# A change to a kernel

A Trainium2 kernel in Tile. Each change is traced through the code before it is run; then its result is given, and at the end why.

## The inputs

From the reference program:

~~~python
D_MODEL = 1024
BATCH = 1
SEQ = 512
DEPTH = 2
DEC_BATCH = 1
DEC_SEQ = 32
PAST_LEN = 128
CHUNK = 64
N_MEM = 256
BRANCH = 2 * D_MODEL
MIX_W = 3 * D_MODEL // 2
MEM_W = D_MODEL // 2
MEM_HEADS = 4
MEM_HD = MEM_W // MEM_HEADS
RW_HD = 64
RW_HEADS = MIX_W // RW_HD
LORA = 64
RW_PROJ = 3 * MIX_W + 2 * LORA
RW_IN = RW_PROJ + MEM_W + BRANCH
DF_HD = 64
DF_HEADS = MIX_W // (2 * DF_HD)
DF_VD = 2 * DF_HD
DF_IN = 3 * MIX_W + MEM_W + BRANCH
Q_BLOCK = 128
N_RWKV = (DEPTH + 1) // 2
N_DIFF = DEPTH // 2
EPS = 1e-6
GN_EPS = 64e-5
NEG_INF = -1e30
kernel_name = 'hybrid_rwkv7_diffattn_stream_step'
~~~

The reference program's inputs, by name, type and shape:

~~~text
x_prompt: float32 [1, 512, 1024]
mem_prompt: float32 [1, 256, 1024]
x_sample: float32 [1, 32, 1024]
state_rwkv: float32 [1, 1, 24, 64, 64]
state_shift: float32 [1, 1, 4736]
cache_k: float32 [1, 1, 128, 12, 128]
cache_v: float32 [1, 1, 128, 12, 128]
cache_mem_k: float32 [2, 1, 256, 4, 128]
cache_mem_v: float32 [2, 1, 256, 4, 128]
norm_w: float32 [2, 1024]
mem_norm_w: float32 [2, 1024]
w_mem_k: float32 [2, 1024, 512]
w_mem_v: float32 [2, 1024, 512]
w_out: float32 [2, 2048, 1024]
final_norm_w: float32 [1024]
rw_in: float32 [1, 1024, 7296]
rw_mu: float32 [1, 4736]
rw_w0: float32 [1, 1536]
rw_w_up: float32 [1, 64, 1536]
rw_a0: float32 [1, 1536]
rw_a_up: float32 [1, 64, 1536]
rw_k_k: float32 [1, 1536]
rw_k_a: float32 [1, 1536]
rw_r_k: float32 [1, 24, 64]
rw_ln_w: float32 [1, 1536]
rw_ln_b: float32 [1, 1536]
df_in: float32 [1, 1024, 7168]
df_lq1: float32 [1, 64]
df_lk1: float32 [1, 64]
df_lq2: float32 [1, 64]
df_lk2: float32 [1, 64]
df_subln: float32 [1, 128]
~~~

## The kernel

This version passes the check below. Parts that the changes do not touch are left out, as marked.

~~~python
import math
from contextlib import ExitStack
from itertools import chain, islice
import concourse.bass as bass
import concourse.tile as tile
from concourse import mybir
from concourse.masks import make_identity
F32 = mybir.dt.float32
F32R = mybir.dt.float32r
BF16 = mybir.dt.bfloat16
I32 = mybir.dt.int32
AF = mybir.ActivationFunctionType
ALU = mybir.AluOpType
AX = mybir.AxisListType
P = 128
D = 1024
KT = D // P
TP = 512
TS = 32
T = TP + TS
TH = T // 2
NS = 16
MIXW = 1536
NPAIR = MIXW // P
NMEM = 256
MH = 4
RW_PROJ = 3 * MIXW + 128
NPROJ = RW_PROJ // P
EPS = 1e-6
# ... lines 30 to 36 left out
HNB = 3
NGATED = 4
MADE = 6
HOP, MAIN = 0.27, 0.126
HOPV = (0.0, 0.57, 0.29)
LATER = 0.75
FULL = ("full", 0, 0, 0)
PLAN = [
# ... lines 45 to 67 left out
MEMPE = 4.8
SHIFTED, KEPT = 13, 24
# ... lines 70 to 76 left out
FILL0 = [4, 4, 4, 4, 2, 6, 2, 2, 2, 6, 2, 18, 4, 4, 2, 2, 0, 8, 12, 4, 8, 14, 10, 6, 14, 2, 0, 2, 2, 2, 2, 2, 2]
FILL1 = [6, 14, 8, 4, 2, 4, 2, 2, 2, 8, 0, 10, 0, 2, 8, 8, 6, 4, 6, 6, 8, 18, 12, 8, 10, 0, 0, 0, 0, 4]
FILL2 = [4, 6, 6, 6, 2, 2, 0, 4, 0, 6, 2, 6, 4, 6]
# ... lines 80 to 85 stand in the diff
CW = 9 * 65
CU = 8 * 65 + 33
ZW = 9 * P
class Queue:
    def __init__(self, trunk, engine):
        self.trunk, self.engine, self.last = trunk, engine, None
# ... lines 92 to 94 left out
class Trunk:
    def __init__(self, ctx, tc, a, outs):
        self.ctx, self.tc, self.nc, self.a, self.o = ctx, tc, tc.nc, a, outs
    def pool(self, name, bufs, space=None, ctx=None, side=None):
        kw = {"reuse_waits": "tile", "side": side} if space is None else {"space": space}
        return (ctx or self.ctx).enter_context(self.tc.tile_pool(name=name, bufs=bufs, **kw))
    def order(self, later, first):
        self.tc.add_manual_dep(later.ins, first.ins.name, mybir.DependencyInfo(
            mybir.DependencyClass.NoSync, mybir.DependencyReason.DATA), reason="order")
    def tie(self, queue, ins):
        if self.ordered:
            if queue.last is not None:
# ... lines 107 to 115 stand in the diff
        self.ve.tensor_tensor(t[:], t[:], x, ALU.mult)
        self.ve.scalar_tensor_tensor(y, t[:], 1.5 * f, y, ALU.add, ALU.mult)
        self.ve.tensor_tensor(t[:], y, y, ALU.mult)
        self.ve.tensor_tensor(t[:], t[:], x, ALU.mult)
        self.ve.scalar_tensor_tensor(t[:], t[:], -10.0 / 3.0 * f ** 2, t[:], ALU.add, ALU.mult)
        self.ve.scalar_tensor_tensor(y, t[:], 5.0 * f ** 4, y, ALU.add, ALU.mult)
    def params(self, p, name, rows, queue=None):
        t = p.tile([P, P], F32, name=name)
        r0 = 0
        for src, n in rows:
            (queue or self.se).dma_start(t[r0 : r0 + n, :], src)
            r0 += n
        return t, r0
    def columns(self, par, name, pool=None, tag="m"):
        src, n = par
        out = self.c.tile([P, n], F32, name=name)
        ps = (pool or self.psm).tile([P, 512], F32, tag=tag, name="ps_par")
# ... lines 133 to 182 left out
        for c0, n, base in ((0, 4, 0), (4, 1, -2)):
# ... lines 184 to 221 left out
    def pads(self, t):
        for c0 in (1024 + 32, 1024 + 96):
            self.nc.gpsimd.memset(t[:, c0 : c0 + 32], 0.0)
    def load(self, src, c0):
        h = KT // 2
# ... lines 227 to 233 stand in the diff
        if self.made:
            return self.made.pop(0)
        w, todo = self.split(self.early.pop(0) if self.early else self.load(src, c0))
        for fn, _ in todo:
            fn()
# ... lines 239 to 249 stand in the diff
        lo = self.wp.tile([P, KT, P], F32R, tag="wlo", name="wlo", bufs=2)
        todo = []
        for q in range(2):
            k = slice(q * KT // 2, (q + 1) * KT // 2)
            todo.append((lambda k=k, q=q: self.ae.copy(hi[:, k], raw[q][:]), 0.0))
            todo.append((lambda k=k, q=q: self.ve.tensor_tensor(lo[:, k], raw[q][:], hi[:, k].bitcast(F32), ALU.subtract),
                         LATER))
        return (hi, lo), todo
    def put_off(self, fn, us=0.0):
        self.later.append((fn, us))
        return fn
    def until(self, fn):
        while any(f is fn for f, _ in self.later):
            self.later.pop(0)[0]()
    def some(self, room):
        us, self.place_no = 0.0, self.place_no + 1
        if len(self.later) > 4:
            room = LATER
        if self.later and 0 < self.later[0][1] <= room and self.place_no > self.acted + 1:
            fn, us = self.later.pop(0)
# ... lines 270 to 274 left out
    def gemm(self, blocks, xs, evac, cols=T, parts=2):
# ... lines 276 to 347 left out
            self.ident = self.c.tile([P, P], F32, name="ident")
            make_identity(self.nc, self.ident[:])
            self.ones = self.c.tile([P, P], F32, name="ones")
            self.nc.gpsimd.memset(self.ones[:], 1.0)
            ss, rs = p.tile([P, 7], F32, name="ss"), self.c.tile([P, 7], F32, name="rs")
# ... lines 353 to 400 left out
            def turned(k):
                ps = ps_t[k] = self.psc.tile([P, 512], F32, tag="c", name="ps_t")
                for i in range(4):
                    self.te.transpose(ps[:, i * P : i * P + P], xp[i][:, k * P : k * P + P], self.ident[:])
            def normed(k):
                ps, hv, c = ps_t.pop(k), self.hh[:, k, :TP], self.nw[0][:, k : k + 1]
                self.ae.activation(hv, ps[:], AF.Copy, scale=c)
                self.ve.scalar_tensor_tensor(self.hl[:, k, :TP], ps[:], c, hv.bitcast(F32), ALU.mult, ALU.subtract)
# ... lines 409 to 489 left out
        mh, ml = self.mem_tiles()
# ... lines 491 to 495 left out
    def shifted(self, j, tag, bufs, w=None):
        p = self.rp
        raw = self.raw0[0]
        self.raw0.reverse()
        made = {}
# ... lines 501 to 510 left out
        def add():
            out = made["out"]
            self.ve.scalar_tensor_tensor(out[:], raw[:, :T], self.mu[:, j : j + 1], out[:], ALU.mult, ALU.add)
# ... lines 514 to 549 left out
        nc, p, pr = self.nc, self.rp, st["pr"]
# ... lines 551 to 557 left out
        sq = p.tile([P, T], F32, tag="tmp", name="sq", bufs=2)
# ... lines 559 to 577 left out
        def turned(q, s, dst, bias):
            h = slice(s * TH, s * TH + TH)
            ps = self.psm.tile([P, 512], F32, tag="m", name="ps_wa")
            self.te.matmul(ps[:, :TH], uh[:, q, :], self.lora[q][:, h], start=True, stop=False)
            self.te.matmul(ps[:, :TH], uz[:, q, :], self.lora[q][:, h], start=False, stop=True)
            self.ae.activation(dst[:, h], ps[:, :TH], AF.Tanh, bias=col(bias), scale=0.5)
# ... lines 584 to 635 left out
        for q, c0, n in ((0, 0, TP), (1, TP, TS)):
# ... lines 637 to 710 left out
        ps = self.psm.tile([P, 512], F32, tag="m", name="ps_bts")
# ... lines 712 to 780 left out
        rows = [(slice(64, 96), slice(96, 128)), (slice(0, 32), slice(32, 64))]
# ... lines 782 to 786 left out
        ps = self.psx.tile([P, 512], F32, tag="x", name="ps_w1")
# ... lines 788 to 794 left out
        ps = self.psx.tile([P, 512], F32, tag="x", name="ps_w2")
# ... lines 796 to 801 left out
    def place(self, st, c):
# ... lines 803 to 805 left out
        A = [at[:, e, f, c // 2] if c < 8 else ats[:, f] for f in (1 - e, e)]
# ... lines 807 to 832 left out
        ps = self.psc.tile([P, 4, P], F32, tag="c", name="ps_c")
# ... lines 834 to 855 left out
        nc, pr = self.nc, st["pr"]
# ... lines 857 to 862 left out
    def rw_sample(self, st):
        nc, p, pr = self.nc, self.rb2, st["pr"]
# ... lines 865 to 868 left out
        ps = self.psm.tile([P, 4, P], F32, tag="m", name="ps_si")
        self.te.transpose(ps[:, 0, :], sl[:], self.ident[:])
        S = p.tile([P, P], F32, tag="ssi", name="ssi", bufs=1)
# ... lines 872 to 876 left out
        nc, pr, yt = self.nc, st["pr"], st["yt"]
        yield
        ps = self.psx.tile([P, 4, P], F32, tag="x", name="ps_yc")
# ... lines 880 to 897 left out
    def shift_out(self):
        ps = self.psm.tile([P, 512], F32, tag="m", name="ps_sh")
        so = self.ma.tile([2 * NPROJ, P], F32, name="sho")
# ... lines 901 to 904 left out
    def state_out(self, S, dst):
        nc, p = self.nc, self.rk0
        ps = self.psm.tile([P, 4, P], F32, tag="m", name="ps_so")
        self.te.transpose(ps[:, 0, :], S[:], self.ident[:])
        so = p.tile([P, 64], F32, tag="so", name="so", bufs=1)
# ... lines 910 to 913 left out
    def gate_evac(self, n):
        nc = self.nc
        sg = self.sg[n % SGB]
        def evac(ps, v):
# ... lines 918 to 921 left out
            done.append(self.put_off(gated, 0.43))
# ... lines 923 to 928 left out
    def gate(self, src, c0):
        self.gates += 1
        sg, _, evac = self.gate_evac(self.gates)
        self.proj(src, c0, evac)
        return sg
    def dest(self, g, sg):
# ... lines 935 to 941 stand in the diff
        nc, p, pr = self.nc, self.rk0, st["pr"]
        yt, bv = st["yt"], st["bv"]
        y = yt[:].rearrange("p i (h v) -> p (i h) v", h=2)
        s = p.tile([P, 10], F32, tag="gs", name="gs", bufs=1)
# ... lines 946 to 949 left out
        self.ve.tensor_tensor(y, y, s[:].unsqueeze(2).to_broadcast(sh), ALU.subtract)
        yield
        sq = p.tile([P, 10, 64], F32, tag="gsq", name="gsq", bufs=1)
        self.ae.activation(sq[:], y, AF.Square)
# ... lines 954 to 959 left out
        for q, c0, n in ((0, 0, TP), (1, TP, TS)):
# ... lines 961 to 979 left out
    def mem_again(self, mh, ml):
        p, w, mo = self.mp, self.mnw[1], [None] * KT
        yield
        for k in range(KT + 2):
            if k <= KT:
                t = p.tile([P, NMEM], F32, tag="memo", name="mo", bufs=2)
                self.se.dma_start(t[:], self.mscr[k // 2][:, k % 2, :] if k < KT else self.rscr[:])
                if k < KT:
                    mo[k] = t
                else:
                    self.rsb = t
            if 0 < k <= KT:
                j = k - 1
                self.ae.activation(mh[:, j, :], mo[j][:], AF.Copy, scale=w[:, j : j + 1])
            if k > 1:
                j = k - 2
                self.ve.scalar_tensor_tensor(ml[:, j, :], mo[j][:], w[:, j : j + 1], mh[:, j, :].bitcast(F32),
                                             ALU.mult, ALU.subtract)
            yield
# ... lines 999 to 1004 left out
        ps = ps_pool.tile([P, 512], F32, tag=ps_tag, name="ps_mkt")
# ... lines 1006 to 1024 left out
        src, out = self.mem_source(i, kind)
        last = None
# ... lines 1027 to 1039 left out
        ps = self.psg.tile([P, 512], F32, tag="g", name="ps_g")
# ... lines 1041 to 1050 left out
    def softmax(self, ps, n, p, pt=None):
        nc = self.nc
        maps, rows = len(ps), ps[0].shape[0]
        nm = p.tile([P, 2], F32, tag="snm", name="snm", bufs=3)
        rs = p.tile([P, 2], F32, tag="srs", name="srs", bufs=3)
# ... lines 1056 to 1063 left out
    def query_evac(self, p, bufs=1):
        q = p.tile([P, T], F32, tag="mq", name="mq", bufs=bufs)
        return q, lambda ps, v: self.ae.mul(q[:, v], ps, P ** -0.5)
    def mem_steps(self, st, i, h, p, two):
# ... lines 1068 to 1083 left out
        ps = self.psm.tile([P, 512], F32, tag="m", name="ps_ck")
# ... lines 1085 to 1087 left out
        groups, made = ((0, 1), (2, 3), (4,)), []
        def scores(tiles):
# ... lines 1090 to 1097 left out
            rs = p.tile([P, 2], F32, tag="mrs", name="mrs", bufs=2)
# ... lines 1099 to 1103 left out
        def weighted():
            tiles, pt, rs = made[-1]
# ... lines 1106 to 1108 left out
        def turned(tiles, pt, _):
            k = len(tiles)
            ps = self.psm.tile([P, 512], F32, tag="m", name="ps_mt2")
            for j in range(2):
                for u in range(k):
                    c = (j * k + u) * P
                    self.te.transpose(ps[:, c : c + P], pt[:, u, j * P : j * P + P], self.ident[:])
            c, d = tiles[0] * P, P - TS if tiles[0] == 4 else 0
            self.ae.copy(pT[:, :, c : c + k * P - d], ps[:, : 2 * k * P].rearrange("p (j c) -> p j c", j=2)[:, :, d:])
# ... lines 1118 to 1132 left out
        turned(*made[1])
        yield
        turned(*made[2])
# ... lines 1136 to 1138 left out
        pool, tag = (self.psm, "m") if self.ordered else (self.psg, "g")
        for c0, n, val in ((0, TP, mv), (TP, TS, cv)):
            po = pool.tile([P, 512], F32, tag=tag, name="ps_mo")
            for j in range(2):
                self.te.matmul(po[:, :n], val[:, j, :], pT[:, j, c0 : c0 + n], start=j == 0, stop=j == 1)
# ... lines 1144 to 1156 stand in the diff
        (self.nc.gpsimd if g % 2 and self.o1 else self.ve).tensor_tensor(lo[:], t, hi[:].bitcast(F32), ALU.subtract)
        return hi, lo
    def put_split(self, tiles):
# ... lines 1160 to 1172 stand in the diff
                came.append((g, self.fetch(p, g)))
        def ahead(n):
            for _ in range(n):
                fetch()
                if came:
                    g, t = came.pop(0)
                    o[g] = self.gated(g, *t)
# ... lines 1180 to 1241 stand in the diff
        tc = self.tc
        self.o1 = None
        self.oscr = [self.dp.tile([P, KT, T], F32, name=f"oscr{q}") for q in range(2)]
        mctx, rctx = ExitStack(), self.rctx
        with ExitStack() as ctx:
            cpool = self.pool("rwc", 1, ctx=mctx, side="right")
            ca, ma = (ctx.enter_context(ExitStack()) for _ in range(2))
# ... lines 1249 to 1267 left out
            def go(kind, pr):
                if kind == "rsq":
                    self.rsqrt(self.r20[:], self.q20[:], self.rk0, "nt")
                elif 0 <= pr < NPAIR:
                    if kind in ("inv", "back", "at"):
                        {"inv": self.rw_invert, "back": self.rw_back, "at": self.rw_at}[kind](sts[pr])
                        return
                    if (kind, pr) not in run:
                        it = run[kind, pr] = self.rw_prep(sts[pr], rkv[pr]) if kind == "prep" else make[kind](sts[pr])
                        next(it)
                    next(run[kind, pr], None)
            blocks, each = [], [0] * NPAIR
            def add(pr, src, c0, make):
                blocks.append((src, c0, make))
                if pr is not None:
                    each[pr] += 6 * KT
# ... lines 1284 to 1298 left out
            def add_mems(i, kind, hl):
                src, out = self.mem_source(i, kind)
# ... lines 1301 to 1304 left out
            mems, came, made = [{} for _ in range(MH)], [], {}
# ... lines 1306 to 1312 left out
            for pr in range(10):
# ... lines 1314 to 1319 left out
                if pr + 3 < NPAIR:
# ... lines 1321 to 1328 left out
            add_query(10, 2)
            mem_gate(11, 2)
            add_query(11, 3)
# ... lines 1332 to 1342 stand in the diff
                    wt, todo = wt
# ... lines 1344 to 1354 stand in the diff
            main = stream()
            def fill(n, each=6):
                while n > 0:
                    for _ in range(min(n, each)):
                        next(main)
# ... lines 1360 to 1362 left out
            for k, n in enumerate(FILL0):
                go("prep", 0)
                if k == 3:
                    go("rsq", 0)
# ... lines 1367 to 1378 left out
            self.zr.append(self.rb2.tile([P, ZW], F32, name="zr2"))
# ... lines 1380 to 1384 left out
            self.at.append(self.rb2.tile([P, 2, 2, 4, 2, 64], F32, name="at2"))
# ... lines 1386 to 1399 left out
            for pr in range(NPAIR):
                mplan = MPLAN.get(pr, ())
                kept = KEPT if pr + 3 == NPAIR else 0
                took = [HOP + sum(us for x in y for kind, d, us, _ in x if 0 <= pr + d < NPAIR) for y in PLAN]
                load = [HOPV[k % 3] + sum(us for x in y for kind, d, _, us in x if 0 <= pr + d < NPAIR) for k, y in enumerate(PLAN)]
# ... lines 1405 to 1446 left out
                if pr + 3 == NPAIR:
                    for _ in range(3):
                        go("prep", pr + 2)
                        fill(KEPT // 3)
                    while self.later:
                        self.later.pop(0)[0]()
                    ca.close()
                    early = self.pool("wo0e", 1, ctx=mctx, side="right")
                    self.ma = self.pool("mem0a", 1, ctx=ma, side="right")
            go("out", NPAIR - 1)
            fill(6)
            next(mit[3], None)
            fill(6)
            ma.close()
# ... lines 1461 to 1539 stand in the diff
        self.kctx.close()
    def blocks1(self):
        w = self.a["df_in"][0]
        cols = []
        for hg in range(3):
            for h in range(4 * hg, 4 * hg + 4):
                cols += [MIXW + h * P, h * P, 2 * MIXW + h * P]
            g = [3 * MIXW + 512 + h * P for h in range(4 * hg, 4 * hg + 4)]
            if hg < 2:
# ... lines 1549 to 1561 stand in the diff
                self.dfp = p = self.pool("df", 1, ctx=c2)
                m1 = c2.enter_context(ExitStack())
                mp = self.pool("mem1a", 1, ctx=m1, side="right")
# ... lines 1565 to 1569 left out
                for t in self.kz:
                    for m in range(2):
                        r = slice(64 - 64 * m, P - 64 * m)
                        nc.gpsimd.memset(t[r, m, :].bitcast(F32), 0.0)
                pe, early = [], iter(order[:MADE])
                def aside():
                    if pe:
                        made.update({g: self.gated(g, *self.fetch(pe[0], g)) for g in islice(early, 2)})
                def free():
                    m1.close()
                    pe.append(self.pool("wo1e", 1, ctx=ctx, side="right"))
                self.groups(w, p, mp, nlam, aside, free)
# ... lines 1582 to 1640 stand in the diff
        pieces, steps = list(pieces), self.steps(self.weights(w, c0), evac)
        for i in range(6 * KT):
            while pieces and pieces[0][0] <= i:
# ... lines 1644 to 1649 stand in the diff
        late = []
        for hg in range(3):
            gr = self.diff_group(hg, p)
            heads = [self.diff_head(gr, j, p, nlam) for j in range(4)]
            sgs, fins, prev = [], [], None
            step = lambda it, *at: [(i, lambda: next(it, None)) for i in at]
            def gate(c0, pieces):
                self.gates += 1
                sg, _, evac = self.gate_evac(self.gates)
                self.block(w, 3 * MIXW + 512 + c0, evac, pieces)
                return sg
            for j, (parts, it) in enumerate(heads):
                h = 4 * hg + j
# ... lines 1663 to 1677 left out
            end = self.diff_end(gr, nlam)
# ... lines 1679 to 1700 left out
            self.block(w, 3 * MIXW + st1["c"], query(st1), step(m0, 4, 14, 14) + step(m1, 20) + step(m0, 28, 40))
            sgs.append(gate(g0 + 3 * P, [fin(2, 10)] + step(m1, 22, 22, 36, 36)))
            sg0 = gate(MIXW + st0["c"], [fin(3, 10)])
            st0["gate"] = lambda sg0=sg0: sg0
            sg1 = gate(MIXW + st1["c"], step(m0, 8) + step(m1, 16, 26, 26, 38))
            st1["gate"] = lambda sg1=sg1: sg1
            late = step(m1, 8, 22)
# ... lines 1708 to 1710 left out
        return st, it
    def diff_group(self, hg, p):
        a, gr = self.a, {"hg": hg, "on": []}
# ... lines 1714 to 1720 stand in the diff
    def cached(self, gr, n):
        h = 4 * gr["hg"]
        self.se.dma_start(gr["c" + n][:], self.a["cache_" + n][0, 0, :, h : h + 4])
    def diff_head(self, gr, j, p, nlam):
        h, o = 4 * gr["hg"] + j, self.o
        st, rows = {}, [slice(0, 64), slice(64, P)]
        def parts():
# ... lines 1728 to 1739 left out
            def queries(ps, c):
                for m in range(2):
                    hi = qp[rows[m], m, c]
# ... lines 1743 to 1748 left out
        def turned(x, n):
            t = p.tile([P, 4, P], F32, tag="kt" if n == 4 else "vt", name="kt" if n == 4 else "vt", bufs=n - 3)
            ps = self.psm.tile([P, 512], F32, tag="m", name="ps_kv")
            for i in range(4):
                self.te.transpose(ps[:, i * P : i * P + P], x[:, i * P : i * P + P], self.ident[:])
            self.ae.copy(t[:], ps[:].rearrange("p (j c) -> p j c", j=4))
            self.se.dma_start(o[n][0, 0, :, h, :].rearrange("(i p) d -> p i d", p=P), t[:])
            return t
        def scores(t):
# ... lines 1758 to 1765 left out
            pt, rs = self.softmax(S, n, p)
# ... lines 1767 to 1839 left out
    def diff_end(self, gr, nlam):
        hg, p, ssb, vs, ss, o = gr["hg"], self.dfp, gr["ssb"], gr["vs"], gr["ss"], self.o
        _, srs = self.softmax([ssb[:, m, :] for m in range(2)], P + TS, p, ssb)
# ... lines 1843 to 1847 left out
        ps = self.psm.tile([P, 512], F32, tag="m", name="ps_saT")
# ... lines 1849 to 1855 left out
        for j in range(4):
            rj = slice(32 * j, 32 * j + 32)
            self.te.matmul(po[rj, :P], aT[:, rj], gr["cv"][:, j, :], start=True, stop=False,
                             tile_position=(0, 32 * j))
        for j in range(4):
            rj = slice(32 * j, 32 * j + 32)
            self.te.matmul(po[rj, :P], aT[:TS, P + 32 * j : P + 32 * j + 32], vs[:, 1, j, :], start=False, stop=True,
                             tile_position=(0, 32 * j))
# ... lines 1864 to 1873 left out
        self.te.transpose(psT[:, :P], os_[:], self.ident[:])
        oT = p.tile([P, P], F32, tag="osT", name="osT")
        self.ae.activation(oT[:], psT[:, :P], AF.Copy, scale=self.subs)
        ask = yield
        while True:
            j, sg = ask
            on = gr["on"][j]
            for t in range(4):
                self.ve.tensor_scalar(on[:, t, :], on[:, t, :], ss[:, 2, 4 * j + t : 4 * j + t + 1], None, ALU.mult)
            ps = self.psm.tile([P, 512], F32, tag="m", name="ps_oT")
            for t in range(4):
                self.te.transpose(ps[:, t * P : t * P + P], on[:, t, :], self.ident[:])
# ... lines 1886 to 1891 stand in the diff
        self.ve.tensor_tensor(rs[:, 1:2], rs[:, 1:2], nlam, ALU.mult)
        self.ve.tensor_scalar(pt[:, 1, :n], pt[:, 1, :n], rs[:, 1:2], None, ALU.mult)
        self.ve.scalar_tensor_tensor(pt[:, 0, :n], pt[:, 0, :n], rs[:, 0:1], pt[:, 1, :n], ALU.mult, ALU.add)
    def run(self):
        PS = bass.MemoryType.PSUM
        self.dp = self.pool("scr", 1, space=bass.MemoryType.DRAM)
        self.psg = self.pool("psg", 3, space=PS)
        self.psm = self.pool("psm", 2, space=PS)
        self.psx = self.pool("psx", 1, space=PS)
        self.psc = self.pool("psc", 2, space=PS)
        self.mem, self.out = {}, set()
# ... lines 1903 to 1905 left out
        self.te, self.ve, self.ae, self.se = (Queue(self, e) for e in (nc.tensor, nc.vector, nc.scalar, nc.sync))
# ... lines 1907 to 1909 left out
        self.hh = hp.tile([P, KT, T], F32R, name="hh")
        self.hl = hp.tile([P, KT, T], F32R, name="hl")
# ... lines 1912 to 1921 left out
        self.bv = [self.rb.tile([P, T], F32, name=f"bv{i}") for i in range(2)]
        self.kctx = ExitStack()
        self.rk0 = self.pool("rwk", 1, ctx=self.kctx, side="right")
# ... lines 1925 to 1931 stand in the diff
        self.layer1()
def tile_kernel(tc, *args):
    with ExitStack() as ctx:
        Trunk(ctx, tc, dict(zip(_INS, args)), args[len(_INS):]).run()
_INS = ['x_prompt', 'mem_prompt', 'x_sample', 'state_rwkv', 'state_shift', 'cache_k', 'cache_v', 'cache_mem_k',
        'cache_mem_v', 'norm_w', 'mem_norm_w', 'w_mem_k', 'w_mem_v', 'w_out', 'final_norm_w', 'rw_in', 'rw_mu', 'rw_w0',
# ... lines 1938 to 1942 left out
def kernel(**inputs):
# ... lines 1944 to 1948 left out
    for name in _INS:
        v = _np.ascontiguousarray(inputs[name])
        arrays[f"in_{name}_dram"] = v
        args.append(nc.dram_tensor(f"in_{name}_dram", v.shape, mybir.dt.from_np(v.dtype), kind="ExternalInput").ap())
    for i, shape in enumerate(_OUTS):
        args.append(nc.dram_tensor(f"out_{i}_dram", shape, F32, kind="ExternalOutput").ap())
# ... lines 1955 to 1958 left out
~~~

## The check

Each version is built for the chip and then run in the instruction-level simulator with its race detector on. The run must end, and the outputs must be finite and agree with the reference within bounds. A version can fail by a data race, a semaphore race, a deadlock, NaN or inf, wrong values, a read of memory that it has not written, or a refusal by the build. The simulator fills memory that was never written with NaN and refuses most reads of bytes that still belong to an earlier tile. Tile gives a tile its slot at its first write; tiles of one tag take their slots in the order in which the code first writes them, while other ready work may be reordered; a deadlock over slots is found when the kernel is built.

## Change 1, to the kernel above

~~~diff
--- before.py
+++ after.py
@@ -80,6 +80,7 @@
 FILL3 = [16, 0, 2, 6]
 OUT_ORDER = [0, 1, 2, 3, 4, 5, 6, 7, 8, 9, 10, 12, 13, 14, 15, 11]
 TAIL = (("fin", 6), ("fin", 6), ("fin", 6), ("fin", 6), ("rsq", 6), ("fin", 54), ("fin", 6), ("fin", 6), ("out", 6))
+ORDER1 = list(range(8)) + [12, 13, 14, 15, 8, 9, 10, 11]
 LAM_INIT = 0.8 - 0.6 * math.exp(-0.3)
 NCL = 3
 NBLK = 34
@@ -107,9 +108,9 @@
                 self.order(ins, queue.last)
             queue.last = ins
         return ins
-    def rsqrt(self, y, x, pool, tag):
+    def rsqrt(self, y, x, pool, tag, t=None):
         nc = self.nc
-        t = pool.tile(list(y.shape), F32, tag=tag, name=tag)
+        t = pool.tile(list(y.shape), F32, tag=tag, name=tag) if t is None else t
         f = 0.375 ** 0.2
         self.ve.tensor_scalar(y.bitcast(I32), x.bitcast(I32), -0.5, float(0x5F3759DF), ALU.mult, ALU.add)
         self.ve.scalar_tensor_tensor(t[:], y, -0.5 * f, y, ALU.mult, ALU.mult)
@@ -227,7 +228,11 @@
         raws = []
         for q in range(2):
             raw = self.wp.tile([P, h, P], F32, tag="raw", name="raw", bufs=RAWS)
-            self.se.dma_start(raw[:], src[q * h * P : (q + 1) * h * P, c0 : c0 + P].rearrange("(k p) c -> p k c", p=P))
+            if isinstance(c0, tuple):
+                g, n = c0[q], D // 2
+                self.se.dma_start(raw[:].rearrange("p k c -> p (k c)"), src[g * P : g * P + P, c0[2] * n : c0[2] * n + n])
+            else:
+                self.se.dma_start(raw[:], src[q * h * P : (q + 1) * h * P, c0 : c0 + P].rearrange("(k p) c -> p k c", p=P))
             raws.append(raw)
         return raws
     def weights(self, src, c0):
@@ -239,11 +244,12 @@
         return w
     def used(self):
         if self.early:
-            w, todo = self.split(self.early.pop(0))
+            self.kept = self.early.pop(0)
+            w, todo = self.split(self.kept)
             for fn, _ in todo:
                 fn()
             self.made.append(w)
-        if self.ahead:
+        if self.ahead and not (self.hold and len(self.ahead) < 15):
             self.early.append(self.load(*self.ahead.pop(0)))
     def split(self, raw):
         hi = self.wp.tile([P, KT, P], F32R, tag="whi", name="whi", bufs=2)
@@ -935,7 +941,9 @@
         return self.o1[g] if self.o1 else sg
     def put(self, g, t):
         self.out.add(g)
-        if not self.o1:
+        if self.o1:
+            self.nc.gpsimd.tensor_copy(self.so[:, g, :], t[:, TP:])
+        else:
             self.se.dma_start(self.oscr[g // 8][:, g % 8, :], t[:])
     def rw_finish(self, st):
         yield
@@ -1144,13 +1152,13 @@
             self.ve.scalar_tensor_tensor(g[:, c0 : c0 + n], sg[:, c0 : c0 + n], 0.5, po[:, :n], ALU.mult, ALU.mult)
         self.put(12 + h, g)
     def fetch(self, p, g):
-        hi = p.tile([P, T], F32R, name=f"hi{g}")
+        hi = p.tile([P, TP], F32R, name=f"hi{g}")
         if self.o1:
             op, tag = self.lows.get(g, (p, f"lo{g}"))
-            return hi, op.tile([P, T], F32R, tag=tag, name=f"lo{g}"), self.o1[g][:]
-        lo = p.tile([P, T], F32R, name=f"lo{g}")
+            return hi, op.tile([P, T], F32R, tag=tag, name=f"lo{g}")[:, :TP], self.o1[g][:, :TP]
+        lo = p.tile([P, TP], F32R, name=f"lo{g}")
         t = lo[:].bitcast(F32)
-        self.se.dma_start(t, self.oscr[g // 8][:, g % 8, :])
+        self.se.dma_start(t, self.oscr[g // 8][:, g % 8, :TP])
         return hi, lo, t
     def gated(self, g, hi, lo, t):
         self.ae.copy(hi[:], t)
@@ -1160,13 +1168,10 @@
         hi, lo, t = tiles
         self.put_off(lambda: self.ae.copy(hi[:], t))
         self.last_split = self.put_off(lambda: self.ve.tensor_tensor(lo[:], t, hi[:].bitcast(F32), ALU.subtract), LATER)
-    def w_out_blocks(self, i):
-        w = self.a["w_out"][i]
-        todo = [(0, 0), (1, 0), (0, 1), (1, 1)] + [(k, q) for k in range(2, KT) for q in range(2)]
-        return [(w[q * D : (q + 1) * D, :], k * P) for k, q in todo]
-    def w_out(self, i, p, order, consume, extra=None, o=None):
-        came, o = [], o or {}
-        left = [g for g in order if g not in o]
+    def w_out_blocks(self, i, order):
+        return [(self.a["w_out"][i], (order[u], order[u + 1], c)) for c in range(2) for u in range(0, len(order), 2)]
+    def w_out(self, p, order, consume, o, so, firsts):
+        came, left, n, h = [], [g for g in order if g not in o], len(order) // 2, D // 4
         def fetch(n=1):
             while left and len(came) < n and (self.o1 or left[0] in self.out):
                 g = left.pop(0)
@@ -1180,62 +1185,86 @@
                     fetch(depth)
         depth = 4 if self.o1 else NGATED
         fetch(depth)
-        half = [[g for g in order if g // 8 == q] for q in range(2)]
-        units = [(k, q, half[q][4 * j : 4 * j + 4], j == 1) for q in range(2) for j in range(2) for k in range(2)]
-        units += [(k, q, half[q], True) for k in range(2, KT) for q in range(2)]
-        ws, ps = {}, {}
-        halves = [slice(0, TH), slice(TH, T)]
-        def products():
-            for k, q, gs, last in units:
-                if (k, q) not in ws:
-                    ws[k, q] = self.weights(None, 0)
-                hi, lo = ws[k, q]
-                ahead(len([g for g in gs if g not in o]))
-                if q == 0 and k not in ps:
-                    pool, tag = (self.psc, "c") if k == 1 else (self.psg, "g")
-                    ps[k] = [pool.tile([P, 512], F32, tag=tag, name="ps_g") for _ in range(2)]
-                end = q == 1 and last
-                for vs in [halves] if k < 2 else [[v] for v in halves]:
-                    for j, g in enumerate(gs):
-                        if k < 2 and (j + k) % 2 == 0:
-                            ahead(1)
-                        if end and extra is not None and j == len(gs) // 2:
-                            extra(k, vs)
-                        for v in vs:
-                            out = ps[k][v.start // TH][:, :TH]
-                            wh, wl = hi[:, g % 8, :], lo[:, g % 8, :]
-                            for x, y in ((wh, o[g][0]), (wh, o[g][1]), (wl, o[g][0])):
-                                self.te.matmul(out, x, y[:, v], start=q == 0 and g == half[0][0] and x is wh and y is o[g][0],
-                                                 stop=end and g == gs[-1] and x is wl)
-                                yield
-                    if vs[-1].stop == T and last:
-                        self.used()
-                    if end:
-                        for v in vs:
-                            consume(k, ps[k][v.start // TH][:, :TH], v)
-        return products(), ahead
-    def square_sums(self, x, p, sums):
-        nc = self.nc
-        k, t, v = x
-        if k == 0:
-            self.ae.activation(sums[:, v], t, AF.Square)
+        banks = [[(self.psg, "g")] * 2 + [(self.psc, "c")] * 2, [(self.psm, "m")] * 2 + [(self.psg, "g")] * 2]
+        small, asked = {}, set()
+        def asks(*us):
+            for g in (g for u in us for g in order[2 * u : 2 * u + 2]):
+                if not self.o1 and g not in asked:
+                    asked.add(g)
+                    self.se.dma_start(so[:, g, :], self.oscr[g // 8][:, g % 8, TP:])
+        def samples(v, raws):
+            c, u = divmod(v, n)
+            if u == 0:
+                pool, tag = (self.psx, "x") if c else (self.psg, "g")
+                small[c] = pool.tile([P, 512], F32, tag=tag, name="ps_o")
+            for q in range(2):
+                for e in range(2):
+                    j = 32 * (2 * q + e)
+                    self.te.matmul(small[c][j : j + 32, e * h : e * h + h], so[:, order[2 * u + q], :],
+                                     raws[q][:, 2 * e : 2 * e + 2, :].rearrange("p k c -> p (k c)"), start=u == 0, stop=u == n - 1,
+                                     tile_position=(0, j))
+            if c == 0 and u + 3 < n:
+                asks(u + 3)
+            if u == n - 1:
+                consume(c, 4, small[c])
+        def products(vs, ps):
+            ws = [self.weights(None, 0) for v in vs]
+            c, us = vs[0] // n, [v % n for v in vs]
+            ahead(len([g for u in us for g in order[2 * u : 2 * u + 2] if g not in o]))
+            for t in range(4):
+                if t % 2:
+                    ahead(1)
+                for u, w in zip(us, ws):
+                    for q in range(2):
+                        oh, ol = o[order[2 * u + q]]
+                        wh, wl = (x[:, 4 * q : 4 * q + 4, :].rearrange("p k c -> p (k c)") for x in w)
+                        for x, y in ((oh, wh), (oh, wl), (ol, wh)):
+                            self.te.matmul(ps[t][:], x[:, t * P : t * P + P], y, start=u == q == 0 and x is oh and y is wh,
+                                             stop=u == n - 1 and q == 1 and x is ol)
+                            yield
+                if us[-1] == n - 1:
+                    consume(c, t, ps[t])
+        def whole():
+            asks(0, 1, 2)
+            yield
+            for v, raws in enumerate(firsts):
+                samples(v, raws)
+            yield
+            ps, v = None, 0
+            while v < 2 * n:
+                if v % n == 0:
+                    ps = [pool.tile([P, 512], F32, tag=tag, name="ps_g") for pool, tag in banks[v // n]]
+                vs = [v, v + 1] if self.o1 and v == 2 * n - 2 else [v]
+                yield from products(vs, ps)
+                for v in vs:
+                    self.used()
+                    if v + 2 < 2 * n:
+                        samples(v + 2, self.kept)
+                v += 1
+        return whole()
+    def token_tile(self, c, i, ps, p, ss):
+        h = D // 2
+        v = slice(c * h, c * h + h)
+        r = self.rows(i)
+        x = self.x1[r, i, v]
+        if i < 4:
+            self.ve.tensor_tensor(x, ps[:], x, ALU.add)
         else:
-            sq = p.tile([P, TH], F32, tag="sqn", name="sqn", bufs=2)
-            self.ae.activation(sq[:], t, AF.Square)
-            self.ve.tensor_tensor(sums[:, v], sums[:, v], sq[:], ALU.add)
-    def token_rms(self, sums, p, tiles=range(5)):
-        nc = self.nc
-        ps = self.psx.tile([P, 512], F32, tag="x", name="ps_n")
-        for i in tiles:
-            c = min(i * P, T - P)
-            for n, t in enumerate(sums):
-                self.te.matmul(ps[:, i : i + 1], t[:, c : c + P], self.ones[:, 0:1], start=n == 0, stop=n == len(sums) - 1)
-        v = slice(tiles[0], tiles[-1] + 1)
-        m = p.tile([P, 5], F32, name=f"tm_m{tiles[0]}")
-        r = p.tile([P, 5], F32, name=f"tm_r{tiles[0]}")
-        self.ve.tensor_scalar(m[:, v], ps[:, v], 1.0 / D, EPS, ALU.mult, ALU.add)
-        self.rsqrt(r[:, v], m[:, v], p, f"tm_t{tiles[0]}")
-        return r
+            q = h // 2
+            for j in range(4):
+                k = slice(j % 2 * q, j % 2 * q + q)
+                self.ve.tensor_tensor(x[:, k], ps[32 * j : 32 * j + 32, k], x[:, k], ALU.add)
+        m0, m1, rs = (ss[r, j, i : i + 1] for j in range(3))
+        self.ae.activation(ps[r, :], x, AF.Square, accum_out=m1 if c else m0)
+        if c == 0:
+            self.ve.tensor_scalar(m0, m0, 1.0 / D, EPS, ALU.mult, ALU.add)
+        else:
+            self.ve.tensor_scalar(m1, m1, 1.0 / D, m0, ALU.mult, ALU.add)
+            self.rsqrt(rs, m1, None, None, ss[r, 3, i : i + 1])
+        return x, rs
+    @staticmethod
+    def rows(i):
+        return slice(0, P) if i < 4 else slice(P - TS, P)
     def layer0(self, mem):
         nc, o = self.nc, self.o
         w = self.a["rw_in"][0]
@@ -1332,11 +1361,12 @@
             rw_gate(11, 10)
             mem_gate(11, 3)
             add_gate(None, sts[11], RW_PROJ + 512 + 11 * P, 0)
-            after = self.w_out_blocks(0)
+            after = self.w_out_blocks(0, OUT_ORDER)
             blocks += [b + (None,) for b in after[:2]]
             def stream():
                 raws = [self.load(*b[:2]) for b in blocks[:2]]
-                wt = self.split(raws.pop(0))
+                mine = raws.pop(0)
+                wt = self.split(mine)
                 for _ in wt[1]:
                     self.put_off(*_)
                 for i, (_, _, make) in enumerate(blocks):
@@ -1344,11 +1374,13 @@
                     self.until(todo[-1][0])
                     if i + 2 < len(blocks):
                         raws.append(self.load(*blocks[i + 2][:2]))
-                    nxt = self.split(raws.pop(0)) if raws else None
+                    now, mine = mine, raws.pop(0) if raws else None
+                    nxt = self.split(mine) if mine else None
                     for _ in nxt[1] if nxt else ():
                         self.put_off(*_)
                     if make is None:
                         self.made.append(wt)
+                        self.firsts.append(now)
                     else:
                         yield from make(wt)
                     wt = nxt
@@ -1461,79 +1493,69 @@
             rctx.close()
             self.mp = self.pool("mem1", 1, ctx=mctx, side="right")
             mh, ml = self.mem_tiles()
-        self.x1 = self.pool("x1", 1).tile([P, KT, T], F32, name="x1")
+        self.x1 = self.pool("x1", 1).tile([P, 5, D], F32, name="x1")
         with ExitStack() as ctx:
             p = self.pool("wo0", 1, ctx=ctx)
-            sums = p.tile([P, T], F32, name="sums")
-            xs, again = [], self.mem_again(mh, ml)
-            def rows(k):
-                if k < KT:
-                    x = p.tile([P, 5, P], F32, tag="xr", name="xr", bufs=2)
-                    f = slice(k * P, k * P + P)
-                    self.se.dma_start(x[:, :4, :], self.a["x_prompt"][0, :, f].rearrange("(i p) c -> p i c", p=P))
-                    self.se.dma_start(x[: P - TS, 4, :], self.a["x_prompt"][0, T - P : TP, f])
-                    self.se.dma_start(x[P - TS :, 4, :], self.a["x_sample"][0, :, f])
-                    xs.append(x)
-            def residual(k, vs):
-                if vs[0].start == 0:
-                    rows(k + 1)
-                for v in vs:
-                    ps = self.psm.tile([P, 512], F32, tag="m", name="ps_x")
-                    o = v.start // P * P
-                    for c in range(o, v.stop, P):
-                        t = min(c, T - P) - o
-                        self.te.transpose(ps[:, t : t + P], xs[k][:, c // P, :], self.ident[:])
-                    self.ae.copy(self.x1[:, k, v], ps[:, v.start - o : v.stop - o])
-            def consume(k, ps, v):
-                x = self.x1[:, k, v]
-                self.ve.tensor_tensor(x, ps, x, ALU.add)
-                self.square_sums((k, x, v), p, sums)
-                if k > 1:
-                    next(again, None)
-            rows(0)
+            again = self.mem_again(mh, ml)
+            for i in range(4):
+                self.se.dma_start(self.x1[:, i, :], self.a["x_prompt"][0, i * P : i * P + P, :])
+            self.se.dma_start(self.x1[self.rows(4), 4, :], self.a["x_sample"][0])
+            nw = p.tile([P, D], F32, name="nw1")
+            self.se.dma_start(nw[:], self.a["norm_w"][1].unsqueeze(0).to_broadcast([P, D]))
+            ss, us = p.tile([P, 4, 5], F32, name="ss1"), {}
+            def consume(c, i, ps):
+                self.token_tile(c, i, ps, p, ss)
+                next(again, None)
+                next(again, None)
+            def normed(i):
+                r = self.rows(i)
+                us[i] = p.tile([P, D], F32, tag="un", name="un", bufs=2)[r, :]
+                self.ve.scalar_tensor_tensor(us[i], self.x1[r, i, :], ss[r, 2, i : i + 1], nw[r, :], ALU.mult, ALU.mult)
+            def turned(i):
+                r, n = self.rows(i), P if i < 4 else TS
+                for b in range(0, KT, KT // 2):
+                    ps = self.psc.tile([P, KT // 2, P], F32, tag="c", name="ps_h")
+                    for j in range(KT // 2):
+                        self.te.transpose(ps[:, j, :n], us[i][:, (b + j) * P : (b + j) * P + P], self.ident[r, r])
+                    hi, lo = (t[:, b : b + KT // 2, i * P : i * P + n] for t in (self.hh, self.hl))
+                    self.ae.copy(hi, ps[:, :, :n])
+                    self.ve.tensor_tensor(lo, ps[:, :, :n], hi.bitcast(F32), ALU.subtract)
             self.ahead = after[2:] + [(self.a[n][1], h * P) for n in ("w_mem_k", "w_mem_v") for h in range(MH)] + self.blocks1()
-            wout, ahead = self.w_out(0, p, OUT_ORDER, consume, residual, made)
+            so, paces, self.firsts = p.tile([P, 16, TS], F32, name="so0"), [1], []
+            wout = self.w_out(p, OUT_ORDER, consume, made, so, self.firsts)
+            next(wout)
             def both():
                 yield from main
+                next(wout)
                 for _ in range(2):
                     self.early.append(self.load(*self.ahead.pop(0)))
                 self.until(self.last_split)
+                paces[0] = 2
                 yield from wout
             both = both()
             def fill2(n):
-                for i in range(n):
+                i = 0
+                while i < n:
                     next(both, None)
-                    if i % 6 == 5:
+                    i += paces[0]
+                    if i % 6 >= 6 - paces[0]:
                         self.some(LATER)
             for kind, n in TAIL:
-                if kind == "split":
-                    ahead(1)
-                else:
-                    go(kind, NPAIR - 1)
+                go(kind, NPAIR - 1)
                 fill2(n)
             for _ in both:
                 pass
             while self.later:
                 self.later.pop(0)[0]()
             self.ordered = False
-            rs = self.token_rms((sums,), p)
             kv = chain(*(self.mem_kv(1, mh, ml, kind, self.psm, "m") for kind in range(2)))
             next(kv)
-            pr = [self.psc.tile([P, 512], F32, tag="c", name="ps_r") for _ in range(2)]
-            for i in range(5):
-                n = P if i < 4 else TS
-                dg = p.tile([P, P], F32, tag="dg", name="dg", bufs=2)
-                self.ve.tensor_scalar(dg[:], self.ident[:], rs[:, i : i + 1], None, ALU.mult)
-                c = i % 4 * P
-                self.te.matmul(pr[i // 4][:, c : c + n], self.ones[:], dg[:, P - n :], start=True, stop=True)
-            for k in range(KT):
-                h = p.tile([P, T], F32, tag="hn", name="hn", bufs=HNB)
-                for q, c, n in ((0, 0, TP), (1, TP, TS)):
-                    self.ve.scalar_tensor_tensor(h[:, c : c + n], self.x1[:, k, c : c + n], self.nw[1][:, k : k + 1],
-                                                   pr[q][:, :n], ALU.mult, ALU.mult)
-                self.ae.copy(self.hh[:, k, :], h[:])
-                nc.gpsimd.tensor_tensor(self.hl[:, k, :], h[:], self.hh[:, k, :].bitcast(F32), ALU.subtract)
+            normed(4)
+            for i in range(4):
+                normed(i)
+                turned((i - 1) % 5)
                 next(kv, None)
+            turned(3)
             for _ in kv:
                 pass
         mctx.close()
@@ -1549,13 +1571,14 @@
                 q, m = ([c + h * P for h in (2 * hg, 2 * hg + 1)] for c in (3 * MIXW, 3 * MIXW + 512 + MIXW))
                 g = [g[0], q[0], g[1], g[2], q[1], g[3], m[0], m[1]]
             cols += g
-        return [(w, c) for c in cols] + self.w_out_blocks(1)
+        return [(w, c) for c in cols] + self.w_out_blocks(1, ORDER1)
     def layer1(self):
         nc, a, o = self.nc, self.a, self.o
         w = a["df_in"][0]
         op = self.pool("o1", 1)
         self.o1 = [op.tile([P, T], F32, tag=f"og{g}", name=f"og{g}") for g in range(16)]
-        order, made = list(range(8)) + [12, 13, 14, 15, 8, 9, 10, 11], {}
+        order, made, self.hold = ORDER1, {}, True
+        self.so = op.tile([P, 16, TS], F32, name="so1")
         self.lows = {g: (op, f"og{order[i - 2]}") for i, g in enumerate(order) if i > 1}
         with ExitStack() as ctx:
             with ExitStack() as c2:
@@ -1582,59 +1605,25 @@
             p = self.pool("wo1", 1, ctx=ctx)
             fw = p.tile([P, D], F32, name="fw")
             self.se.dma_start(fw[:], a["final_norm_w"].unsqueeze(0).to_broadcast([P, D]))
-            sums = p.tile([P, T], F32, name="sums")
-            ys = [p.tile([P, D], F32, name=f"fy{i}") for i in range(5)]
-            rows = [P] * 4 + [TS]
-            def transposed(s, pool, tag, tiles=range(5)):
-                for i in tiles:
-                    ps = pool[i].tile([P, 512], F32, tag=tag[i], name="ps_f")
-                    for k in range(4):
-                        c = min(i * P, T - P)
-                        self.te.transpose(ps[:, k * P : k * P + P], self.x1[:, 4 * s + k, c : c + P], self.ident[:])
-                    yield i, slice(P - rows[i], P), ps
-            def consume(k, ps, v):
-                x = self.x1[:, k, v]
-                if k == KT - 1:
-                    cuts = (TH, 3 * P, TP, T) if v.start else (0, TH)
-                    for c, e in zip(cuts, cuts[1:]):
-                        x = self.x1[:, k, c:e]
-                        self.ve.tensor_tensor(x, ps[:, c - v.start : e - v.start], x, ALU.add)
-                        self.ae.activation(last[:, c:e], x, AF.Square)
-                    if not v.start:
-                        pn.append(begun((0, 1), self.psx, "x"))
-                        pn.append(begun((2, 3, 4), self.psc, "c"))
-                    finish((2, 3, 4) if v.start else (0, 1))
+            ss = p.tile([P, 4, 5], F32, name="ss2")
+            h = D // 2
+            def consume(c, i, ps):
+                r = self.rows(i)
+                x, rs = self.token_tile(c, i, ps, p, ss)
+                if c == 0:
+                    self.ve.tensor_tensor(x, x, fw[r, :h], ALU.mult)
                     return
-                self.ve.tensor_tensor(x, ps, x, ALU.add)
-                self.square_sums((k, x, v), p, sums)
-                if k == 3 and v.start:
-                    for i, n, pf in transposed(0, [self.psm] * 5, "mmmmm"):
-                        self.ve.tensor_tensor(ys[i][n, :512], pf[n, :], fw[n, :512], ALU.mult)
-            last = p.tile([P, T], F32, name="last")
-            rs, invd, epsd = (p.tile([P, n], F32, name=f"fr{i}") for i, n in enumerate((5, 1, 5)))
-            nc.gpsimd.memset(invd[:], 1.0 / D)
-            nc.gpsimd.memset(epsd[:], EPS / P)
-            pn = []
-            def begun(tiles, pool, tag):
-                ps = pool.tile([P, 512], F32, tag=tag, name="ps_n")
-                self.te.matmul(ps[:, : len(tiles)], self.ones[:], epsd[:, : len(tiles)], start=True, stop=False)
-                for j, i in enumerate(tiles):
-                    c = min(i * P, T - P)
-                    self.te.matmul(ps[:, j : j + 1], sums[:, c : c + P], invd[:], start=False, stop=False)
-                return ps
-            def finish(tiles):
-                ps = pn.pop(0)
-                for j, i in enumerate(tiles):
-                    c = min(i * P, T - P)
-                    self.te.matmul(ps[:, j : j + 1], last[:, c : c + P], invd[:], start=False, stop=i == tiles[-1])
-                v = slice(tiles[0], tiles[-1] + 1)
-                self.rsqrt(rs[:, v], ps[:, : len(tiles)], p, f"tm_t{tiles[0]}")
-                for i, n, pf in transposed(1, [self.psm, self.psm, self.psc, self.psm, self.psg], "mmcmg", tiles):
-                    r = rs[n, i : i + 1]
-                    self.ve.scalar_tensor_tensor(ys[i][n, 512:], pf[n, :], r, fw[n, 512:], ALU.mult, ALU.mult)
-                    self.ae.activation(ys[i][n, :512], ys[i][n, :512], AF.Copy, scale=r)
-                    self.se.dma_start(o[0][0, i * P : i * P + P, :] if i < 4 else o[1][0], ys[i][n, :])
-            for _ in self.w_out(1, p, order, consume, o=made)[0]:
+                self.ve.scalar_tensor_tensor(x, x, rs, fw[r, h:], ALU.mult, ALU.mult)
+                y = self.x1[r, i, :]
+                self.ae.activation(y[:, :h], y[:, :h], AF.Copy, scale=rs)
+                self.se.dma_start(o[0][0, i * P : i * P + P, :] if i < 4 else o[1][0], y)
+            wout = self.w_out(p, order, consume, made, self.so, self.firsts)
+            next(wout)
+            next(wout)
+            self.hold = False
+            for _ in range(2):
+                self.early.append(self.load(*self.ahead.pop(0)))
+            for _ in wout:
                 pass
         self.hctx.close()
     def block(self, w, c0, evac, pieces=()):
@@ -1644,6 +1633,8 @@
                 pieces.pop(0)[1]()
             next(steps)
         self.used()
+        if isinstance(self.ahead[0][1], tuple):
+            self.firsts = self.firsts[-1:] + [self.kept]
         for _, fn in pieces:
             fn()
     def groups(self, w, p, mp, nlam, aside, free):
@@ -1714,7 +1705,7 @@
         gr["ck"] = p.tile([P, 4, P], F32, tag="ck", name="ck")
         gr["cv"] = p.tile([P, 4, P], F32, tag="cv", name="cv")
         gr["ckT"] = p.tile([P, 4, P + TS], F32, tag="ckT", name="ckT")
-        gr["vs"] = p.tile([TS, 2, 4, P], F32, tag="vs", name="vs")
+        gr["vs"] = self.x1[:TS, 4, :].rearrange("p (i j c) -> p i j c", i=2, j=4)
         gr["ssb"] = p.tile([P, 2, 160], F32, tag="ssb", name="ssb")
         gr["ss"] = p.tile([P, 3, 16], F32, tag="oss", name="oss")
         return gr
@@ -1886,6 +1877,7 @@
             g = self.dest(4 * hg + j, sg)
             self.ve.scalar_tensor_tensor(g[:, :TP], ps[:], self.subs, sg[:, :TP], ALU.mult, ALU.mult)
             self.ve.tensor_tensor(g[:, TP:], oT[:, 32 * j : 32 * j + 32], sg[:, TP:], ALU.mult)
+            self.put(4 * hg + j, g)
             ask = yield
     def combine(self, pt, rs, n, nlam):
         nc = self.nc
@@ -1925,7 +1917,7 @@
         self.q20, self.r20 = (self.rk0.tile([P, NS + 10], F32, name=f"q20{i}") for i in range(2))
         self.yt = [self.rk0.tile([P, 5, P], F32, name="yt1")]
         self.bv.append(self.rk0.tile([P, T], F32, name="bv3"))
-        self.early, self.made, self.ahead = [], [], []
+        self.early, self.made, self.ahead, self.hold = [], [], [], False
         self.mctx = ExitStack()
         self.mp = self.pool("mem0", 1, ctx=self.mctx)
         self.layer0(self.inputs())
~~~

### Trace

1. Hunks in order.
- `ORDER1` becomes a constant; `rsqrt` accepts a scratch `t`.
- `load`: a tuple `c0` loads rows `g*P`, 512 columns, into tag "raw" (4×128).
- `used`: keeps `self.kept`; loads are gated by `hold`.
- `put`: a GpSimd copy into `self.so` in layer 1.
- `fetch`: hi and lo shrink to TP columns.
- `w_out_blocks`, `w_out`: token-major products, `samples` with column tiles, PSUM tags g, c, m, x.
- `token_tile` and `rows` replace the square sums.
- `stream`: records `self.firsts`.
- Layer 0 tail: `x1` is [P,5,D]; new `nw`, `ss`, `so`, `normed`, `turned`; a changed `fill2`.
- Layer 1: `hold`, `so1`, a new `consume`; `block` records firsts.
- `vs` aliases `x1[:TS,4]`; `diff_end` calls `put`; `hold` is initialised.

2. Weight blocks. n = 8, so there are 16 blocks; block v holds groups `order[2u], order[2u+1]` and half c = v//8. In `split`, `hi[:, 4q:4q+4]` comes from `raw[q]`, and `products` reads `x[:, 4*q:4*q+4]` as 512 columns for `order[2u+q]`. The indices agree.

3. Layer 0 weight pipeline. `stream` leaves `made=[w0,w1]` and `firsts=[raw0,raw1]`; `both` loads `early=[b2,b3]`. At v=0 the products pop w0, `used` splits b2 with `kept`=b2, and `samples(2, kept)` follows. At v=7, `samples(9)` opens on c=1, u=1, after `samples(8)` at v=6 made `small[1]`. At v=13, `samples(15)` closes c=1. v=14 and v=15 split the first two memory blocks. With whi/wlo at `bufs=2`, the split of b(v+2) is written after products(v), which frees its slot.

4. Is `self.firsts` the list that `w_out` iterates? `self.firsts` is bound and passed, `next(wout)` runs only `asks`, and `stream` appends to that same list when it reaches the last two blocks inside `yield from main`. Whether `main` is already past those blocks at the binding depends on fill counts that are left out; the earlier `weights(None,0)` had the same stream ending in `both`.

5. `so` reads in layer 0. `asks(0,1,2)` covers groups 0 to 5. `samples(u)` asks u+3 for u ≤ 4, so u=7 (groups 15, 11) is asked in `samples(4)`, after products(2). `asks` has no `in self.out` guard: has group 11 been put by then? `samples(0)` runs only after `yield from main` ends. TAIL has 102 fill units with "out" last, after 96. The stream remainder is the gate block of pair 11 (48 steps) less the 12 of the two `fill(6)` calls, 36 steps, if that block is what is left after the pair loop. With pace 2, the 60 remaining units then give about 30 steps, little more than one v (4×2×3 = 24 matmuls). `samples(4)` needs three v's, 72 steps. The old TAIL delivered `ahead` in a similar window. The exact remainder is in lines left out; the printed counts put the ask of 11 after the "out" step.

6. `ahead` in products: `fetch` stops at `left[0] in self.out`. Group 11 is needed at u=7, long after TAIL. `ahead(len(...))` gates one group per turn of its loop, so `o[g]` exists for both groups of u.

7. `samples` accumulation. Four matmuls per u go to partitions 0, 32, 64, 96 with `tile_position=(0, j)` matching the output start; columns are `e*256`. All four have `start` at u=0. The Trainium skill, PSUM — Partial Sum Buffer, states that a first matmul clears bits only on the quadrants it writes, and that different column tiles may share a bank. The four groups stay independent. Both operands are F32 (`so`, `raw`). Quadrant j holds q=j//2, e=j%2, and `token_tile` reads `ps[32j:32j+32, k]` with k from `j % 2`, exactly the written columns. The q parts are summed into `x`. One input is PSUM and one is SBUF, so the two-SBUF-quadrant rule does not apply.

8. The `Square` into `ps[r, :]`. It writes fp32 into PSUM after the adds that read it; Tile orders this within the tile. For i=4 it writes partitions 96 to 127 over all 512 columns, and nothing reads them. `m0`, `m1`, `rs` and the scratch `ss[r,3,i]` are written before they are read, and c=0 precedes c=1 for each i: `consume(0,4)` runs at v=5 and `consume(1,4)` at v=13.

9. PSUM slots for tag g (3 slots). `small[0]` takes one and ps[0], ps[1] take two. The c=1 tiles ps[2], ps[3] are first written at v=8, after `consume(0,t)` at v=7 and `small[0]` at v=5. Tag c has 2 slots, used by c=0 and later by `ps_h`. Tag m is held by c=1 from v=8, after TAIL; the memory blocks use m after v=15. Does a fourth g tile appear during c=0? `small[0]` is written after `main` ends in layer 0, and after `groups` in layer 1. `small[1]` on x opens at v=6, after TAIL's last step. No cycle forms.

10. `mem_again` yields 1+10 times; ten `consume` calls give 20 `next` calls, so `mh` and `ml` are complete before `kv`.

11. `normed` and `turned`, tag "un" with `bufs=2`: the order is normed 4, normed 0, turned 4, normed 1, turned 0, and so on to turned 3. Each new write follows the reader of the tile two back. `turned(4)` transposes [32,128] at partitions 96 to 127 with `ident[96:,96:]` into `ps[:, j, :32]`. Both operands start at 96, a legal row-tile position per the Trainium skill, TensorE: Matmul & The Clock Gate. Each `ps_h` tile is written from one row tile only. Whether the builder derives position 96 unaided, the Trainium skill does not say. Columns 512 to 543 of `hh` and `hl` are written for i=4.

12. Layer 1 with `hold`. `ahead` ends in 16 tuple blocks. At len 16 b0 loads and at len 15 b1 loads; at 14 loading stops. With the df blocks ending at N: after `used` of block N-4, N-1 is loaded and `ahead[0]` is a tuple. `kept` is then N-2, N-1, b0 and b1 after blocks N-4 to N-1, so `firsts=[b0,b1]` and `made=[w0,w1]`. The four raw tiles stay live until `samples`, and no raw load is written before them.

13. The paired last step. At v=13, `made` is [w14,w15] after `used` splits b15. `vs=[14,15]` pops both, in the two whi slots. The loop variable is rebound to 15, so `v += 1` gives 16. `stop` falls on u=7, q=1. `used` finds empty lists.

14. `so1` against `lows`. `lo` of group g reuses tag `og{order[i-2]}`. `put` is now a further reader of og, written in the code before `aside` fetches groups 0, 1, 2 onward, provided their finish comes earlier, which `gated` already needs. `put(12+h)` covers the memory groups. GpSimd copies SBUF to SBUF, which is legal.

15. `vs` in `x1[:TS,4,:]` is 2×4×128 = 1024 columns at partitions 0 to 31, never used by the sample rows at 96 to 127. `x1` grows from 17,408 to 20,480 bytes, and `so1` adds 2 KiB, less 4 KiB for `vs`. The totals cannot be formed from the printed lines.

16. Final norm. c=0 squares `x` and then multiplies by `fw[:h]`; c=1 scales both halves by `rs` once. Tile orders the Square read before the in-place multiply.

17. No printed line leads to a fault. The open risks are SBUF space, the builder's handling of the transpose at partition 96, and the unguarded `asks` read of group 11 in `oscr`. That read is the riskiest new access, and `if c == 0 and u + 3 < n: asks(u + 3)` defers it past TAIL's "out". The forecast is a pass.

Verdict before the run: it passes the check (chance of passing: 62 in 100).

### Result

The version passed the check. It also gave the right result on a Trainium2 chip.

## Why change 1 passed

A near version read memory that it had not written, or went out of bounds:

~~~text
RuntimeError: Attempt to read data for sbuf tensor so1_11955 (id: 1121) accessed memory that's potentially conflicting with
  - lo12_10773 (line 1159, 
~~~

From that version to this one:

~~~diff
--- before.py
+++ after.py
@@ -1878,4 +1878,5 @@
             self.ve.scalar_tensor_tensor(g[:, :TP], ps[:], self.subs, sg[:, :TP], ALU.mult, ALU.mult)
             self.ve.tensor_tensor(g[:, TP:], oT[:, 32 * j : 32 * j + 32], sg[:, TP:], ALU.mult)
+            self.put(4 * hg + j, g)
             ask = yield
     def combine(self, pt, rs, n, nlam):
~~~

`samples` takes the 32 sample tokens only from `so[:, order[2 * u + q], :]`, and in layer 1 `asks` loads nothing because of `not self.o1`. The only printed writer of `so1` is `tensor_copy(self.so[:, g, :], t[:, TP:])` in `put`, so `put` must run for all 16 groups. `self.put(12 + h, g)` covers 12 to 15. The added `self.put(4 * hg + j, g)` in `diff_end` covers 0 to 11 (3 values of `hg`, 4 of `j`).

The near version lacks that line, so 12 of the 16 slices stay unwritten, and `ORDER1` starts with groups 0 and 1. The message names a read of `so1_11955` over bytes of `lo12_10773`, a layer 0 tile: its line 1159 is `lo = p.tile([P, TP], F32R, name=f"lo{g}")`, the branch of `fetch` taken while `self.o1` is unset. The only printed reader of `so1` is the matmul in `samples`. The rule comes from the message (here, the bytes of an earlier tile may not be read) and the coverage from the code. On a chip, stale bytes would enter the sample rows (not run).

The kernel before the change needed no `put` there: `fetch` read `self.o1[g]` over all T columns, and `self.o1 or left[0] in self.out` skipped the guard.

The trace in hindsight. The forecast was right. Steps 7, 12 and 13 carried it. Step 14 treated `put` mainly as a reader of og and did not count the `diff_end` call as the writer of `so1` for groups 0 to 11.

Step 12 is false in "after `used` of block N-4, N-1 is loaded": with `early` two deep, as `both` sets it, block j loads j+4, so N-5 loads N-1 and N-4 loads b0. Its `kept` sequence holds.

Steps 4, 5 and 15 rested on left-out lines. Step 5 needed no guess about the stream remainder: 96 units at pace 2 give 48 steps, below 72. The build and the chip run settle space and the transpose at partition 96.

To carry over. When a change adds a buffer that is filled slice by slice through a helper such as `put`, list every index the reader takes and find the call that writes each one, in every producer path.
